# A change to a kernel

A Trainium2 kernel in raw Bass. Each change is traced through the code before it is run; then its result is given, and at the end why.

## The inputs

From the reference program:

~~~python
D_MODEL = 1024
BATCH = 1
SEQ = 256
DEPTH = 1
EPS = 1e-6
ROPE_THETA = 10000.0
Q_BLOCK = 128
A_HEADS = 8
A_HEAD_DIM = 64
A_WIDTH = A_HEADS * A_HEAD_DIM
MOBA_BLOCK = 256
MOBA_TOPK = 3
B_HEADS = 8
B_NOPE = 64
B_ROPE = 32
B_QK = B_NOPE + B_ROPE
B_V = 64
B_Q_RANK = 384
B_KV_RANK = 256
B_WIDTH = B_HEADS * B_V
D_FF = 4 * D_MODEL
IN_SPLITS = (A_WIDTH, A_WIDTH, A_WIDTH, B_Q_RANK, B_KV_RANK, B_ROPE, D_MODEL, D_MODEL)
IN_WIDTH = sum(IN_SPLITS)
kernel_name = "hybrid_gated_moba_mla_block"
_drawn_inputs = setup_inputs
def setup_inputs(seed: int = 0) -> dict:
    key = jax.random.key(seed)
    ks = jax.random.split(key, 15)
    def dense(k, fan_in, shape):
        return jax.random.normal(k, shape, jnp.float32) * fan_in ** -0.5
    def gain(k, shape):
        return 1.0 + 0.02 * jax.random.normal(k, shape, jnp.float32)
    return {
        "x": jax.random.normal(ks[0], (BATCH, SEQ, D_MODEL), jnp.float32),
        "g_mix": gain(ks[1], (DEPTH, D_MODEL)),
        "w_in": dense(ks[2], D_MODEL, (DEPTH, D_MODEL, IN_WIDTH)),
        "b_gate": 0.02 * jax.random.normal(ks[3], (DEPTH, 2, D_MODEL), jnp.float32),
        "g_cq": gain(ks[4], (DEPTH, B_Q_RANK)),
        "w_q_up": dense(ks[5], B_Q_RANK, (DEPTH, B_Q_RANK, B_HEADS * B_QK)),
        "g_ckv": gain(ks[6], (DEPTH, B_KV_RANK)),
        "w_kv_up": dense(ks[7], B_KV_RANK, (DEPTH, B_KV_RANK, B_HEADS * (B_NOPE + B_V))),
        "w_o_a": dense(ks[8], A_WIDTH, (DEPTH, A_WIDTH, D_MODEL)),
        "w_o_b": dense(ks[9], B_WIDTH, (DEPTH, B_WIDTH, D_MODEL)),
        "w_out": dense(ks[10], D_MODEL, (DEPTH, D_MODEL, D_MODEL)),
        "g_mlp": gain(ks[11], (DEPTH, D_MODEL)),
        "w_ff1": dense(ks[12], D_MODEL, (DEPTH, D_MODEL, D_FF)),
        "w_ff2": dense(ks[13], D_FF, (DEPTH, D_FF, D_MODEL)),
        "g_final": gain(ks[14], (D_MODEL,)),
    }
def setup_inputs(seed=0):
    import zlib
    import numpy as np
    out = dict(_drawn_inputs(seed))
    spreads = {}
    factors = {'g_mix': 8.0, 'b_gate': 8.0, 'g_cq': 8.0, 'g_ckv': 8.0, 'g_mlp': 9.054, 'g_final': 8.278}
    for name, (base, spread) in spreads.items():
        noise = np.random.default_rng([zlib.crc32(name.encode()), seed]).standard_normal(out[name].shape)
        drawn = base * np.exp(spread * noise) if base else spread * noise
        out[name] = jnp.asarray(drawn.astype(out[name].dtype))
    for name, factor in factors.items():
        out[name] = (out[name] * factor).astype(out[name].dtype)
    return out
~~~

## The kernel

This version passes the check below. Parts that the changes do not touch are left out, as marked.

~~~python
from contextlib import ExitStack
import numpy as np
import concourse.bass as bass
from concourse import mybir
F32 = mybir.dt.float32
F32R = mybir.dt.float32r
BF16 = mybir.dt.bfloat16
ALU = mybir.AluOpType
ACT = mybir.ActivationFunctionType
AX_X = mybir.AxisListType.X
P = 128
SEQ, D = 256, 1024
TT = SEQ // P
KT = D // P
A_HEADS, A_DIM = 8, 64
A_WIDTH = A_HEADS * A_DIM
B_HEADS, B_NOPE, B_ROPE, B_V = 8, 64, 32, 64
B_QK = B_NOPE + B_ROPE
Q_RANK, KV_RANK = 384, 256
D_FF = 4 * D
EPS = 1e-6
ROPE_THETA = 10000.0
SCALE_A = float(A_DIM) ** -0.5
SCALE_B = float(B_QK) ** -0.5
MASKED = -3.0e38
ROOT_D = float(D) ** 0.5
QUART = 256
HALF = 512
COL_QA, COL_KA, COL_VA = 0, A_WIDTH, 2 * A_WIDTH
COL_CQ = 3 * A_WIDTH
COL_CKV = COL_CQ + Q_RANK
CKV_W = KV_RANK + B_ROPE
COL_GATE = COL_CKV + CKV_W
CQ, CKV, KA, QA, VA, QB0, QB1, KVB0, KVB1, GATE0 = range(10)
NGATE = 2 * D // HALF
CHUNKS = GATE0 + NGATE
SHAPE = {CQ: (Q_RANK, KT), CKV: (CKV_W, KT), KA: (HALF, KT), QA: (HALF, KT), VA: (HALF, KT),
         QB0: (4 * B_QK, 3), QB1: (4 * B_QK, 3), KVB0: (HALF, 2), KVB1: (HALF, 2)}
SHAPE.update({GATE0 + n: (HALF, KT) for n in range(NGATE)})
SLOTS = 4
SLOT_W = 2048
UNITS_OF = {}
_u = 0
for _c in range(CHUNKS):
    _n = 2 if SHAPE[_c][1] == KT else 1
    UNITS_OF[_c] = (_u, _n, SHAPE[_c][1] // _n)
    _u += _n
U_GATE = UNITS_OF[GATE0][0]
U_WO = _u
U_OUT = U_WO + 4
U_FF = U_OUT + 4
FF_CHUNKS = D_FF // HALF
UNITS = U_FF + 4 * FF_CHUNKS
AHEAD = SLOTS - 1
GROUPS = [(path, t, range(h, h + (4 >> t))) for path in range(2) for t in range(TT)
          for h in range(0, 8, 4 >> t)]
NG = len(GROUPS)
PAIRS = NG // 2
SCORE_SLOT = (3, 8, 12, 16, 21, 25)
TURN_SLOT = (7, 11, 15, 20, 24, 28)
VALUE_SLOT = (8, 12, 16, 21, 25, 29)
S_BANK = 4
S_HALF = HALF // 2
O_GROUP = [max(g for g in range(NG) if GROUPS[g][:2] == (path, t)) for path in range(2) for t in range(TT)]
T_BANK = (6, 4)
O_BANK = 7
QK_BANK = (7, 4, 5, 6)
Y_BANK = (2, 0, 2, 0)
WARM_UP = 36
ROW_BANK = (2, 3, 0, 1)
U_BANK = 4
S3, S1, S2, S4, A11, A12, A22, A21 = range(8)
LEFTS = 7 * P
B11, T1, B21, B22, T3, T2, T4 = range(7)
P1, P2, P3, P4, P5, P6, P7 = 5, 2, 1, 6, 0, 3, 7
PRODUCTS = ((P1, A11, B11), (P4, A22, T4), (P7, S3, T3), (P5, S1, T1), (P2, A12, B21), (P6, S2, T2), (P3, S4, B22))
FAST = FF_CHUNKS - 1
def rope_tables(dim):
    half = dim // 2
    inv = np.power(np.float32(ROPE_THETA), -np.arange(half, dtype=np.float32) / np.float32(half))
    ang = np.arange(SEQ, dtype=np.float32)[:, None] * inv.astype(np.float32)[None, :]
    cos, sin = np.cos(ang).astype(np.float32), np.sin(ang).astype(np.float32)
    c = np.concatenate([cos, cos], axis=1).reshape(TT, P, dim).transpose(1, 0, 2)
    s = np.concatenate([-sin, sin], axis=1).reshape(TT, P, dim).transpose(1, 0, 2)
    return np.ascontiguousarray(np.stack([c, s], axis=1))
def hybrid_block(nc, x, g_mix, w_in, b_gate, g_cq, w_q_up, g_ckv, w_kv_up, w_o_a, w_o_b, w_out,
                 g_mlp, w_ff1, w_ff2, g_final, rope_a, rope_b, out):
    x_v = x[0].rearrange("(t p) d -> p t d", p=P)
    out_v = out[0].rearrange("(t p) d -> p t d", p=P)
    w_in_v = w_in[0].rearrange("(k p) n -> p k n", p=P)
    w_q_v = w_q_up[0].rearrange("(k p) n -> p k n", p=P)
    w_kv_v = w_kv_up[0].rearrange("(k p) n -> p k n", p=P)
    w_o_v = [w_o_a[0].rearrange("(k p) n -> p k n", p=P), w_o_b[0].rearrange("(k p) n -> p k n", p=P)]
    w_out_v = w_out[0].rearrange("(k p) n -> p k n", p=P)
    w1_v = w_ff1[0].rearrange("(k p) n -> p k n", p=P)
    with ExitStack() as ctx:
        def sb(name, shape, dt):
            return ctx.enter_context(nc.sbuf_tensor(name, shape, dt))
        def sem(name):
            return ctx.enter_context(nc.semaphore(name))
# ... lines 101 to 110 left out
        prob = sb("prob", [P, 4, HALF], F32)
# ... lines 112 to 116 left out
        ident_h = sb("ident_h", [P, P], BF16)
        causal = sb("causal", [P, P], BF16)
# ... lines 119 to 123 left out
        negmax = sb("negmax", [P, NG, 4], F32)
        rowsum = sb("rowsum", [P, 4, 8], F32)
        rrow = sb("rrow", [P, 4, 8], F32)
# ... lines 127 to 135 left out
        ps = ctx.enter_context(nc.psum_tensor("ps", [P, 8, HALF], F32))
        N_MIX, N_CQ, N_CKV, N_MLP, N_FIN = 0, 2, 4, 6, 8
        R_QA, R_QB = 10, 12
# ... lines 139 to 143 left out
        oT_hi = lat_hi[:, :, :].rearrange("p (path k) s -> p path k s", path=2)
        oT_lo = lat_lo[:, :, :].rearrange("p (path k) s -> p path k s", path=2)
# ... lines 146 to 151 left out
        final_rows = qkT_b[:, 0, :, :].rearrange("p (t a) b -> p t (a b)", t=TT)
        x_landed = [sem(f"x_landed{t}") for t in range(TT)]
        gmix_landed = sem("gmix_landed")
        gcol_landed = sem("gcol_landed")
        tab_landed = sem("tab_landed")
        bias_landed = sem("bias_landed")
        grow_landed = sem("grow_landed")
        first_landed = sem("first_landed")
        raw_landed = [sem(f"raw_landed{s}") for s in range(SLOTS)]
        out_stored = sem("out_stored")
        zeroed = sem("zeroed")
        const_ready = sem("const_ready")
        whi_ready = sem("whi_ready")
        wlo_ready = sem("wlo_ready")
        chunk_half = sem("chunk_half")
        w2_used = sem("w2_used")
        x_turned = sem("x_turned")
        xT_hi_done = sem("xT_hi_done")
        xT_lo_done = sem("xT_lo_done")
        chunk_done = sem("chunk_done")
        act_read = sem("act_read")
        ssq_done = sem("ssq_done")
        var_done = sem("var_done")
        rstd_done = sem("rstd_done")
        lat_rows = sem("lat_rows")
        latT = sem("latT")
        latT_hi = sem("latT_hi")
        latT_lo = sem("latT_lo")
        rope_part = sem("rope_part")
        rows_dve = sem("rows_dve")
        rows_act = sem("rows_act")
        krope_done = sem("krope_done")
# ... lines 184 to 189 stand in the diff
        pT_ready = sem("pT_ready")
        pv_done = sem("pv_done")
        rrow_ready = sem("rrow_ready")
        p_scaled = sem("p_scaled")
        oT_hi_done = sem("oT_hi_done")
        oT_lo_done = sem("oT_lo_done")
        gate_lin = sem("gate_lin")
        gate_done = sem("gate_done")
        y_done = sem("y_done")
        m_part = sem("m_part")
        m_rows = sem("m_rows")
        m_turned = sem("m_turned")
        mT_hi = sem("mT_hi")
        mT_lo = sem("mT_lo")
        mix_done = sem("mix_done")
        res_done = sem("res_done")
        h_rows = sem("h_rows")
        h_turned = sem("h_turned")
        hT_hi = sem("hT_hi")
        hT_lo = sem("hT_lo")
        u_done = sem("u_done")
        u_act = sem("u_act")
        u_sq = sem("u_sq")
        u_turned = sem("u_turned")
        uT_hi_done = sem("uT_hi_done")
        uT_lo_done = sem("uT_lo_done")
        ff_done = sem("ff_done")
        w1_hi = sem("w1_hi")
        w1_lo = sem("w1_lo")
        w2_hi = sem("w2_hi")
        w2_lo = sem("w2_lo")
        last_hi = sem("last_hi")
# ... lines 222 to 251 left out
        def used(u):
            for c in range(CHUNKS):
                first, n, _ = UNITS_OF[c]
# ... lines 255 to 263 left out
        def bcast(ap, n):
            return ap.unsqueeze(1).broadcast_to([P, n, ap.shape[-1]])
        def unit_source(u):
            for c in range(CHUNKS):
                first, n, kts = UNITS_OF[c]
                if first <= u < first + n:
# ... lines 270 to 274 left out
                    col = {CQ: COL_CQ, CKV: COL_CKV, KA: COL_KA, QA: COL_QA, VA: COL_VA}.get(
                        c, COL_GATE + (c - GATE0) * HALF)
                    return w_in_v[:, k0:k0 + kts, col:col + w]
            if u < U_OUT:
                n, path = divmod(u - U_WO, 2)
                return w_o_v[path][:, :, n * HALF:(n + 1) * HALF]
# ... lines 281 to 289 left out
        def _(sp):
            def load_unit(u):
                s, src = u % SLOTS, unit_source(u)
                dst = raw[:, s, 0:unit_width(u)].rearrange("p (k n) -> p k n", k=src.shape[1])
                if u >= SLOTS:
                    sp.wait_ge(wlo_ready, 2 * (u - SLOTS) + 2)
                if u == 0:
                    half = src.shape[1] // 2
                    sp.dma_start(dst[:, 0:half, :], src[:, 0:half, :]).then_inc(first_landed, 16)
                    dst, src = dst[:, half:, :], src[:, half:, :]
                sp.dma_start(dst, src).then_inc(raw_landed[s], 16)
            def ff_slot(j):
                return raw[:, (U_FF + j) % SLOTS, :]
            def load_w1(c, p):
# ... lines 304 to 307 left out
                cols = c * HALF + p * 256
                sp.dma_start(ff_slot(p).rearrange("p (k n) -> p k n", k=KT),
                             w1_v[:, :, cols:cols + 256]).then_inc(raw_landed[(U_FF + p) % SLOTS], 16)
# ... lines 311 to 351 left out
        def _(pool):
            pool.memset(ident[:, :], 0.0).then_inc(zeroed, 1)
            pool.memset(ident_h[:, :], 0.0).then_inc(zeroed, 1)
            pool.memset(causal[:, :], 0.0).then_inc(zeroed, 1)
            pool.memset(neg_half[:, :], -0.5).then_inc(zeroed, 1)
            pool.wait_ge(zeroed, 4)
            for m in (ident, ident_h):
                pool.affine_select(out=m[:, :], in_=m[:, :], compare_op=ALU.not_equal, fill=1.0, base=0,
                                   pattern=[[-1, P]], channel_multiplier=1).then_inc(const_ready, 1)
            pool.affine_select(out=causal[:, :], in_=causal[:, :], compare_op=ALU.is_ge, fill=MASKED, base=0,
                               pattern=[[-1, P]], channel_multiplier=1).then_inc(const_ready, 1)
            with nc.allow_non_contiguous_dma(reason="columns of gains, a few KB"):
# ... lines 364 to 369 left out
            def inverse_root(src, dst, w, width, rest=EPS):
                pool.tensor_scalar(var[:, dst:dst + w], src, 1.0 / width, rest, ALU.mult,
                                   ALU.add).then_inc(var_done, 1)
                n_var[0] += 1
                pool.wait_ge(var_done, n_var[0])
                pool.tensor_tensor(rstd[:, dst:dst + w], var[:, dst:dst + w], neg_half[:, 0:w],
# ... lines 376 to 378 left out
            def scaled(src, dst, factor):
                pool.tensor_scalar(rstd[:, dst:dst + TT], rstd[:, src:src + TT], factor, None,
# ... lines 381 to 394 left out
            pool.wait_ge(scored, NG // 2)
            pool.dma_start(g_mlp_row, g_mlp[0].partition_broadcast(P)).then_inc(grow_landed, 16)
            pool.dma_start(g_fin_row, g_final.partition_broadcast(P)).then_inc(grow_landed, 16)
            def sum_blocks(c, p):
# ... lines 399 to 401 left out
                pool.dma_start(raw[:, s, HALF:2 * HALF], rows_of[:, 0, 0:HALF], accum_op=ALU.add)\
                    .then_inc(t1_summed[p], 16)
                pool.wait_ge(t3_landed[p], 16 * c)
                pool.dma_start(t3_raw[:, p, :], rows_of[:, 1, HALF:D], accum_op=ALU.add)\
                    .then_inc(t3_summed[p], 16)
            for t in range(TT):
                first = ssq[:, SSQ_MLP + 2 * t:SSQ_MLP + 2 * t + 1]
                pool.wait_ge(ssq_done, 6 + 2 * t + 1)
                pool.tensor_scalar(var[:, 10:11], first, 1.0 / D, EPS, ALU.mult, ALU.add).then_inc(var_done, 1)
# ... lines 411 to 431 left out
        def _(act):
            def copy(dst, src, scale=1.0):
                return nc.scalar.activation(dst, src, ACT.Copy, scale=scale)
# ... lines 435 to 446 left out
            def squares(src, n, col, junk):
                nc.scalar.activation(junk, src, ACT.Square, accum_out=ssq[:, col:col + 1]).then_inc(ssq_done, 1)
# ... lines 449 to 451 left out
            def qkT_copy(e):
                act.wait_ge(qk_turned, e + 1)
                bank = QK_BANK[e % 4]
                src = ps[:, bank, :].rearrange("p (b s) -> p b s", b=4)
                if e < 4:
                    which, t = 1 - e // 2, e % 2
                    copy(qkT_a[:, which, :, t * P:(t + 1) * P], src).then_inc(qkT_ready, 1)
                else:
                    which, c, t = (e - 4) // 4, (e - 4) % 4 // 2, e % 2
                    copy(qkT_b[0:B_QK, which, 4 * c:4 * c + 4, t * P:(t + 1) * P],
                         src[0:B_QK, :, :]).then_inc(qkT_ready, 1)
            def up_rows(c, t):
                src = chunk(c, t).rearrange("p (h n) -> p h n", h=4)
                slot = 2 * ((c - QB0) % 2) + t
                dst = rows[:, slot, 0:4 * B_QK].rearrange("p (h n) -> p h n", h=4)
                if c >= KVB0:
# ... lines 468 to 471 left out
                    copy(v_b[:, t, h * B_V:(h + 4) * B_V].rearrange("p (h n) -> p h n", h=4),
                         src[:, :, B_NOPE:B_NOPE + B_V], r)
# ... lines 474 to 477 left out
                copy(dst[:, :, 0:B_NOPE], src[:, :, 0:B_NOPE], r).then_inc(rows_act, 1)
# ... lines 479 to 481 left out
            with nc.allow_non_contiguous_dma(reason="a column of gains, 4 KB"):
                act.dma_start(gcol[:, 0:KT], g_mix[0].rearrange("(k p) -> p k", p=P)).then_inc(gmix_landed, 16)
            act.wait_ge(zeroed, 4)
            nc.scalar.activation(rrow[:, 0, 0:TT], neg_half[:, :], ACT.Exp)
# ... lines 486 to 505 left out
            for t in range(TT):
                squares(cq_rows[:, t, :], Q_RANK, N_CQ + t, prob[:, 2 + t, 0:Q_RANK])
# ... lines 508 to 512 left out
            act.wait_ge(lat_rows, 4)
            for t in range(TT):
                squares(ckv_rows[:, t, :], KV_RANK, N_CKV + t, prob[:, 2 + t, 0:KV_RANK])
            high_unit(7)
            act.wait_ge(gcol_landed, 32)
            for k in range(5):
                if k % 2 == 0:
                    act.wait_ge(latT, k // 2 + 1)
                copy(lat_hi[:, k, :], ps[:, 4 + k // 2, (k % 2) * SEQ:(k % 2 + 1) * SEQ],
                     gcol[:, KT + k:KT + k + 1]).then_inc(latT_hi, 1)
            high_unit(8)
            high_unit(9)
            high_unit(10)
            qkT_copy(0)
            qkT_copy(1)
            high_unit(11)
            high_unit(12)
            qkT_copy(2)
            qkT_copy(3)
            for t in range(TT):
                copy(v_a[:, t, :], chunk(VA, t), rstd[:, N_MIX + t:N_MIX + t + 1]).then_inc(act_read, 1)
            high_unit(13)
            up_both(QB0)
            high_unit(14)
            up_both(QB1)
            high_unit(15)
            qkT_copy(4)
            qkT_copy(5)
            up_both(KVB0)
            high_unit(16)
            qkT_copy(6)
            qkT_copy(7)
# ... lines 545 to 551 stand in the diff
                    col = g % 2 * S_HALF + i // 2 * keys
                    e = nc.scalar.activation(prob[:, g % 2, i * keys:(i + 1) * keys],
                                             ps[:, S_BANK + i % 2, col:col + keys], ACT.Exp,
                                             bias=negmax[:, g, i:i + 1],
                                             accum_out=rowsum[:, 2 * path + t, h:h + 1])
                e.then_inc(p_ready, 1)
            def tanh_rows(q):
                for t in range(TT):
                    act.wait_ge(gate_lin, TT * q + t + 1)
                    nc.scalar.activation(gates[:, t, q * HALF:(q + 1) * HALF],
                                         gates[:, t, q * HALF:(q + 1) * HALF], ACT.Tanh,
                                         scale=0.5).then_inc(gate_done, 1)
            def oT_high(j):
                path, t = divmod(j, 2)
                act.wait_ge(pv_done, O_GROUP[j] + 1)
                copy(oT_hi[:, path, :, t * P:(t + 1) * P],
                     ps[:, O_BANK, :].rearrange("p (b s) -> p b s", b=4)).then_inc(oT_hi_done, 1)
            def pT_copy(g):
                act.wait_ge(p_turned, g + 1)
                if g >= 2:
                    act.wait_ge(pv_done, g - 1)
                copy(prob[:, 2 + g % 2, :], ps[:, T_BANK[g % 2], :]).then_inc(pT_ready, 1)
            up_both(KVB1)
            qkT_copy(8)
            qkT_copy(9)
            high(U_GATE + AHEAD, 0)
            qkT_copy(10)
            qkT_copy(11)
            high(U_GATE + AHEAD, 1)
            for pair in range(PAIRS):
                if 2 * pair - 1 in O_GROUP:
                    oT_high(O_GROUP.index(2 * pair - 1))
                exps(2 * pair)
                exps(2 * pair + 1)
                high(U_GATE + AHEAD + 1 + pair, 0)
                pT_copy(2 * pair)
                pT_copy(2 * pair + 1)
                high(U_GATE + AHEAD + 1 + pair, 1)
                if pair in (2, 4):
                    tanh_rows(pair // 2 - 1)
            oT_high(3)
            tanh_rows(NGATE - 2)
            high_unit(U_GATE + AHEAD + 1 + PAIRS)
# ... lines 595 to 608 left out
            def res_squares(i, done, col):
                act.wait_ge(done, i + 1)
                t, n = divmod(i, 2)
                squares(xs[:, t, n * HALF:(n + 1) * HALF], HALF, col + i, prob[:, i, :])
# ... lines 613 to 625 left out
            def relu(c, p):
                act.wait_ge(u_done, c * 2 + p + 1)
                nc.scalar.activation(prob[:, p, :], ps[:, 4 + p, :], ACT.Relu).then_inc(u_act, 1)
# ... lines 629 to 654 left out
            def relu_square(c, p):
                act.wait_ge(u_done, c * 2 + p + 1)
                nc.scalar.activation(prob[:, p, :], ps[:, U_BANK, :], ACT.Relu).then_inc(u_act, 1)
                act.wait_ge(u_act, c * 2 + p + 1)
                nc.scalar.activation(rows[:, 2 * p + 1, :], prob[:, p, :], ACT.Square).then_inc(u_sq, 1)
# ... lines 660 to 713 left out
            def final_act(t, n):
# ... lines 715 to 719 left out
                cols = slice(n * HALF, (n + 1) * HALF)
                copy(final_rows[:, t, cols], final_rows[:, t, cols],
# ... lines 722 to 730 left out
            squares(xs[:, 1, HALF:HALF + QUART], QUART, SSQ_FIN + 3, prob[:, 3, 0:QUART])
# ... lines 732 to 736 left out
        def _(dve):
# ... lines 738 to 750 left out
            def rotate(src, dst, tab, t, r, heads, dim, tmp_a, tmp_b, done, before):
# ... lines 752 to 754 left out
                shape = dict(h=heads)
                a = tmp_a.rearrange("p (h n) -> p h n", **shape)
                b = tmp_b.rearrange("p (h n) -> p h n", **shape)
                cos, sin = bcast(tab[:, 0, t, :], heads), bcast(tab[:, 1, t, :], heads)
                nc.vector.scalar_tensor_tensor(out=a, in0=src, scalar=r, in1=cos, op0=ALU.mult, op1=ALU.mult)
                nc.vector.scalar_tensor_tensor(out=b[:, :, 0:half], in0=src[:, :, half:dim], scalar=r,
                                               in1=sin[:, :, 0:half], op0=ALU.mult, op1=ALU.mult)
                nc.vector.scalar_tensor_tensor(out=b[:, :, half:dim], in0=src[:, :, 0:half], scalar=r,
# ... lines 763 to 766 left out
                nc.vector.tensor_tensor(dst, a, b, ALU.add).then_inc(done, 1)
            def rotate_a(c):
                for t in range(TT):
                    src = chunk(c, t).rearrange("p (h n) -> p h n", h=A_HEADS)
                    col = (N_MIX if c == KA else R_QA) + t
                    slot = 2 * (c - KA) + t
                    rotate(src, rows[:, slot, :].rearrange("p (h n) -> p h n", h=A_HEADS), tab_a, t,
                           rstd[:, col:col + 1], A_HEADS, A_DIM, prob[:, 0, :],
                           prob[:, 1, :], rows_dve, slot)
            def rotate_qb(c):
                for t in range(TT):
                    src = chunk(c, t).rearrange("p (h n) -> p h n", h=4)[:, :, B_NOPE:B_QK]
                    slot = 2 * (c - QB0) + t
                    dve.wait_ge(rows_act, slot + 1)
                    dst = rows[:, slot, 0:4 * B_QK].rearrange("p (h n) -> p h n", h=4)[:, :, B_NOPE:B_QK]
                    rotate(src, dst, tab_b, t, rstd[:, R_QB + t:R_QB + t + 1], 4, B_ROPE,
                           prob[:, 0, 0:4 * B_ROPE], prob[:, 1, 0:4 * B_ROPE], rows_dve, 4 + slot)
            def spread_kb(c):
                for t in range(TT):
                    slot = 2 * (c - KVB0) + t
                    dve.wait_ge(qk_turned, 4 + slot + 1)
                    dst = rows[:, slot, 0:4 * B_QK].rearrange("p (h n) -> p h n", h=4)[:, :, B_NOPE:B_QK]
                    nc.vector.tensor_copy(dst, bcast(k_rope[:, t, :], 4)).then_inc(rows_dve, 1)
# ... lines 790 to 798 left out
            for u in range(1, 7):
                low_unit(u)
            dve.wait_ge(tab_landed, 32)
            dve.wait_ge(rstd_done, RSTD_MIX)
            for t in range(TT):
                dve.wait_ge(lat_rows, 3 + t)
                rotate(chunk(CKV, t)[:, KV_RANK:CKV_W].rearrange("p (h n) -> p h n", h=1),
                       k_rope[:, t:t + 1, :], tab_b, t, rstd[:, N_MIX + t:N_MIX + t + 1], 1, B_ROPE,
                       k_tmp[:, 0, :], k_tmp[:, 1, :], krope_done, t)
            low_unit(7)
            dve.wait_ge(gcol_landed, 32)
            for k in range(5):
                dve.wait_ge(latT_hi, min(k // 2 * 2 + 2, 5))
                nc.vector.scalar_tensor_tensor(out=lat_lo[:, k, :],
                                               in0=ps[:, 4 + k // 2, (k % 2) * SEQ:(k % 2 + 1) * SEQ],
                                               scalar=gcol[:, KT + k:KT + k + 1],
                                               in1=lat_hi[:, k, :].bitcast(F32),
                                               op0=ALU.mult, op1=ALU.subtract).then_inc(latT_lo, 1)
            low_unit(8)
            rotate_a(KA)
            low_unit(9)
            low_unit(10)
            dve.wait_ge(rstd_done, RSTD_QA)
            rotate_a(QA)
            low_unit(11)
            low_unit(12)
            low_unit(13)
            dve.wait_ge(rstd_done, RSTD_QB)
            rotate_qb(QB0)
            low_unit(14)
            rotate_qb(QB1)
            low_unit(15)
# ... lines 831 to 845 stand in the diff
                r = rrow[:, 2 * path + t, heads[0]:heads[0] + n]
                dve.wait_ge(p_ready, g + 1)
                nc.vector.reciprocal(r, rowsum[:, 2 * path + t, heads[0]:heads[0] + n]).then_inc(rrow_ready, 1)
                dve.wait_ge(rrow_ready, g + 1)
                p = prob[:, g % 2, :].rearrange("p (h k) -> p h k", h=n)
                nc.vector.tensor_tensor(p, p, r.unsqueeze(2).broadcast_to([P, n, keys]),
                                        ALU.mult).then_inc(p_scaled, 1)
            def oT_low(j):
                path, t = divmod(j, 2)
                dve.wait_ge(oT_hi_done, j + 1)
                nc.vector.tensor_tensor(oT_lo[:, path, :, t * P:(t + 1) * P],
                                        ps[:, O_BANK, :].rearrange("p (b s) -> p b s", b=4),
                                        oT_hi[:, path, :, t * P:(t + 1) * P].bitcast(F32),
                                        ALU.subtract).then_inc(oT_lo_done, 1)
            def gate_rows(q):
                for t in range(TT):
                    g = gates[:, t, q * HALF:(q + 1) * HALF]
                    nc.vector.scalar_tensor_tensor(out=g, in0=chunk(GATE0 + q, t),
                                                   scalar=rstd[:, N_MIX + t:N_MIX + t + 1], in1=g,
                                                   op0=ALU.mult, op1=ALU.add).then_inc(gate_lin, 1)
# ... lines 866 to 872 stand in the diff
                p_scale(2 * pair + 1)
                low_unit(U_GATE + AHEAD + 1 + pair)
                if pair % 2 == 1:
                    if pair == 1:
                        dve.wait_ge(bias_landed, 32)
                    gate_rows(pair // 2)
            oT_low(3)
            low_unit(U_GATE + AHEAD + 1 + PAIRS)
            gate_rows(NGATE - 1)
            def gated(i):
                t, n = divmod(i, 2)
                if i:
                    dve.wait_ge(m_rows, i)
                for path in range(2):
                    q = 2 * path + n
                    dve.wait_ge(gate_done, TT * q + t + 1)
                    dve.wait_ge(y_done, 2 * i + path + 1)
                    m = nc.vector.scalar_tensor_tensor(out=prob[:, path, :],
                                                       in0=gates[:, t, q * HALF:(q + 1) * HALF],
                                                       scalar=1.0, in1=ps[:, Y_BANK[i] + path, :],
                                                       op0=ALU.add, op1=ALU.mult)
                m.then_inc(m_part, 1)
                dve.wait_ge(m_part, i + 1)
                nc.vector.tensor_tensor(rows[:, i, :], prob[:, 0, :], prob[:, 1, :], ALU.add)\
                    .then_inc(m_rows, 1)
            def turned_low(j, hi_done, ready, t, half, scale):
                dve.wait_ge(hi_done, j + 1)
                nc.vector.scalar_tensor_tensor(out=xT_lo[:, 4 * half:4 * half + 4, t * P:(t + 1) * P],
                                               in0=ps[:, 4 + j, :].rearrange("p (b s) -> p b s", b=4),
                                               scalar=scale,
                                               in1=xT_hi[:, 4 * half:4 * half + 4, t * P:(t + 1) * P].bitcast(F32),
                                               op0=ALU.mult, op1=ALU.subtract).then_inc(ready, 1)
# ... lines 905 to 917 left out
            def residual(i, done, ready):
# ... lines 919 to 921 left out
                nc.vector.tensor_tensor(xr, ps[:, ROW_BANK[i], :], xr, ALU.add).then_inc(ready, 1)
# ... lines 923 to 956 left out
            def block_sums(c, p, first=False):
# ... lines 958 to 963 left out
                nc.vector.tensor_tensor(t2, b12, b22, ALU.add).then_inc(t_part, 1)
                dve.wait_ge(t_part, c * 2 + p - 1)
                nc.vector.tensor_tensor(t4, t2, b21, ALU.add).then_inc(t24_ready, 1)
# ... lines 967 to 991 left out
            def left_sums(c, p):
# ... lines 993 to 995 left out
                nc.vector.tensor_tensor(r[:, S3:S1 + 1, :], r[:, A11:A22 + 1:2, :], bcast(r[:, A21, :], 2),
                                        ALU.subtract).then_inc(s_part, 1)
                dve.wait_ge(s_part, n + 1)
                nc.vector.tensor_tensor(r[:, S2, :], r[:, S1, :], r[:, A11, :], ALU.add).then_inc(s_part, 1)
# ... lines 1000 to 1009 left out
            def add_rows0(t):
# ... lines 1011 to 1014 left out
                for n in range(2):
                    xr = xs[:, t, n * HALF:(n + 1) * HALF]
                    nc.vector.tensor_tensor(xr, ps[:, ROW_BANK[2 * t + n], :], xr, ALU.add).then_inc(rows0_read, 1)
            def combine_banks():
# ... lines 1019 to 1021 left out
                nc.vector.tensor_tensor(c11, ps[:, P2, :], c11, ALU.add).then_inc(bank_read, 1)
# ... lines 1023 to 1025 left out
                nc.vector.scalar_tensor_tensor(out=q_sum, in0=ps[:, P5, :], scalar=-1.0, in1=v_sum, op0=ALU.mult,
                                               op1=ALU.add).then_inc(bank_read, 1)
                nc.vector.scalar_tensor_tensor(out=c12, in0=ps[:, P3, :], scalar=-1.0, in1=c12, op0=ALU.mult,
                                               op1=ALU.add).then_inc(bank_read, 1)
                nc.vector.tensor_tensor(c21, ps[:, P4, :], c21, ALU.add).then_inc(bank_read, 1)
                dve.wait_ge(bank_read, 5)
                nc.vector.tensor_tensor(c21, ps[:, P7, :], c21, ALU.add).then_inc(bank_read, 1)
                nc.vector.scalar_tensor_tensor(out=c22, in0=ps[:, P7, :], scalar=-1.0, in1=c22, op0=ALU.mult,
                                               op1=ALU.add).then_inc(bank_read, 1)
            def combine_rows():
                c11, c12, c21, c22 = (xs[:, t, n * HALF:(n + 1) * HALF] for t in range(TT) for n in range(2))
                dve.wait_ge(bank_read, 7)
                nc.vector.tensor_tensor(c11, c11, p1_copy, ALU.add).then_inc(comb_part, 1)
                nc.vector.tensor_tensor(c12, c12, q_sum, ALU.add).then_inc(comb_part, 1)
                nc.vector.tensor_tensor(c21, c21, v_sum, ALU.subtract).then_inc(comb_part, 1)
                nc.vector.tensor_tensor(c22, c22, q_sum, ALU.add).then_inc(comb_part, 1)
                dve.wait_ge(comb_part, 4)
            def square(c, p):
                dve.wait_ge(u_act, c * 2 + p + 1)
                nc.vector.scalar_tensor_tensor(out=prob[:, 2 + p, :], in0=ps[:, 4 + p, :], scalar=0.0,
                                               in1=prob[:, p, :], op0=ALU.max, op1=ALU.mult)\
# ... lines 1047 to 1095 left out
            def gain(n):
                cols = slice(n * HALF, (n + 1) * HALF)
                dve.wait_ge(fin_res, n + 1)
                nc.vector.tensor_tensor(final_rows[:, 0, cols], xs[:, 0, cols], g_fin_row[:, cols],
                                        ALU.mult).then_inc(fin_gain, 1)
            def sum_three(t, a, b, c):
                nc.vector.scalar_tensor_tensor(out=var[:, N_FIN + t:N_FIN + t + 1], in0=ssq[:, a:a + 1], scalar=b,
                                               in1=ssq[:, c:c + 1], op0=ALU.add, op1=ALU.add).then_inc(fin_sum, 1)
# ... lines 1104 to 1115 left out
            nc.vector.tensor_tensor(tail, ps[:, U_BANK, 0:QUART], tail, ALU.add).then_inc(fin_res, 1)
            dve.wait_ge(fin_res, 5)
            nc.vector.scalar_tensor_tensor(out=prob[:, 0, 0:QUART], in0=tail, scalar=1.0, in1=tail,
# ... lines 1119 to 1129 left out
        def _(pe):
            def product(dst, a_hi, a_lo, b_hi, b_lo, start, stop):
                nc.tensor.matmul(dst, a_hi, b_hi, start=start, stop=False)
                nc.tensor.matmul(dst, a_hi, b_lo, start=False, stop=False)
                return nc.tensor.matmul(dst, a_lo, b_hi, start=False, stop=stop)
            def turn(bank, srcs, width, done):
                for b, src in enumerate(srcs):
                    m = nc.tensor.transpose(ps[0:width, bank, b * P:(b + 1) * P], src, ident[:, :])
# ... lines 1138 to 1167 left out
            def turn_qk(e):
                slot = e % 4
                pe.wait_ge(rows_dve, e + 1)
                if e >= 4:
                    pe.wait_ge(rows_act, e - 4 + 1)
                    pe.wait_ge(qkT_ready, e - 3)
                    turn(QK_BANK[e % 4], blocks(rows[:, slot, 0:4 * B_QK], B_QK), B_QK, qk_turned)
                else:
                    turn(QK_BANK[e % 4], blocks(rows[:, slot, :]), P, qk_turned)
# ... lines 1177 to 1181 left out
                turn(5, [tiles[k][:, t, :] for k in (2, 3) for t in range(TT)], P, latT)
                turn(6, [tiles[k][:, t, :] for k in (4,) for t in range(TT)], P, latT)
            pe.wait_ge(const_ready, 3)
            for _ in range(WARM_UP):
                nc.tensor.matmul(ps[:, 0, 0:P], ident_h[:, :], causal[:, :], start=True, stop=True)
            for t in range(TT):
                pe.wait_ge(x_landed[t], 16)
            for b in range(4):
                turn(4 + b, [xs[:, t, k * P:(k + 1) * P] for k in (2 * b, 2 * b + 1) for t in range(TT)],
                     P, x_turned)
            for k in range(KT):
                pe.wait_ge(xT_lo_done, k + 1)
                proj(CQ, k)
            proj_all(CKV)
            proj_all(KA, 0, 6)
            turn_latents()
            proj_all(KA, 6)
            proj_all(QA, 0, 6)
            pe.wait_ge(latT_lo, 2)
            turn_qk(0)
            turn_qk(1)
            proj_all(QA, 6)
            proj_all(VA, 0, 6)
            pe.wait_ge(latT_lo, 5)
            turn_qk(2)
            turn_qk(3)
            proj_all(VA, 6)
            proj_all(QB0)
            proj_all(QB1)
            turn_qk(4)
            turn_qk(5)
            proj_all(KVB0)
# ... lines 1214 to 1235 stand in the diff
                    dst = ps[:, S_BANK + i % 2, i // 2 * keys:(i // 2 + 1) * keys]
                    if path == 0:
                        b = h % 2 * A_DIM
# ... lines 1239 to 1246 stand in the diff
                if g == 0:
                    pe.wait_ge(qkT_ready, 12)
                elif g % 2 == 0:
                    pe.wait_ge(pT_ready, g - 1)
                turn(T_BANK[g % 2], blocks(prob[:, g % 2, :]), P, p_turned)
            def values(g):
                path, t, heads = GROUPS[g]
                pe.wait_ge(pT_ready, g + 1)
                if g == 0:
                    pe.wait_ge(act_read, 2)
                if g == NG // 2:
                    pe.wait_ge(rows_act, 8)
                if g - 1 in O_GROUP:
                    pe.wait_ge(oT_lo_done, O_GROUP.index(g - 1) + 1)
                v = (v_a, v_b)[path]
                for i in range(0, len(heads), 2):
                    for kb in range(t + 1):
                        for j in (i, i + 1):
                            h, b = heads[j], j * (t + 1) + kb
                            m = nc.tensor.matmul(ps[h % 2 * 64:h % 2 * 64 + 64, O_BANK, h // 2 * P:(h // 2 + 1) * P],
                                                 v[:, kb, h * 64:(h + 1) * 64],
                                                 prob[:, 2 + g % 2, b * P:(b + 1) * P],
                                                 start=(kb == 0), stop=(kb == t))
                m.then_inc(pv_done, 1)
            for slot in range(NGATE * KT):
# ... lines 1272 to 1279 stand in the diff
                    values(g + 1)
                if slot in SCORE_SLOT:
                    scores(SCORE_SLOT.index(slot))
                if slot in TURN_SLOT:
                    g = 2 * TURN_SLOT.index(slot)
                    turn_p(g)
                    turn_p(g + 1)
                proj(GATE0 + slot // KT, slot % KT)
            def mixer_out(i):
                t, n = divmod(i, 2)
                for path in range(2):
                    u = U_WO + 2 * n + path
                    if t == 0:
                        pe.wait_ge(wlo_ready, 2 * u + 2)
                    if path == 0:
                        if i == 0:
                            pe.wait_ge(oT_lo_done, 4)
                            pe.wait_ge(gate_lin, TT * (NGATE - 1))
                        elif i == 1:
                            pe.wait_ge(gate_lin, TT * NGATE)
                        else:
                            pe.wait_ge(m_part, i - 1)
                    for k in range(4):
                        m = product(ps[:, Y_BANK[i] + path, :], oT_hi[:, path, k, t * P:(t + 1) * P],
                                    oT_lo[:, path, k, t * P:(t + 1) * P],
                                    whi[:, u % SLOTS, k * HALF:(k + 1) * HALF],
                                    wlo[:, u % SLOTS, k * HALF:(k + 1) * HALF], k == 0, k == 3)
                    m.then_inc(y_done, 1)
            def turn_m(i):
                pe.wait_ge(m_rows, i + 1)
                if i == 0:
                    pe.wait_ge(p_ready, NG)
                turn(4 + i, blocks(rows[:, i, :]), P, m_turned)
            def out_proj(i, k0, k1):
                t, n = divmod(i, 2)
                for k in range(k0, k1):
                    u = U_OUT + 2 * n + k // 4
                    if t == 0 and k % 4 == 0:
# ... lines 1318 to 1345 left out
            def mlp_in(p):
                s = (U_FF + p) % SLOTS
                four = ps[:, U_BANK, :].rearrange("p (b s) -> p b s", b=4)
                for f, dst in enumerate((four[:, 0:4:3, :], four[:, 1:3, :])):
                    for k in range(KT):
                        w = slice(k * 256 + f * P, k * 256 + (f + 1) * P)
                        h_hi, h_lo = (h[:, k, :].rearrange("p (t s) -> p t s", t=TT) for h in (xT_hi, xT_lo))
                        m = product(dst, whi[:, s, w], wlo[:, s, w], h_hi, h_lo, k == 0, k == KT - 1)
                return m
            def mlp_out_rows(t, p):
                s = (U_FF + 2 + p) % SLOTS
                for f in range(2):
                    a = (slice(None), 2 * p + f, slice(t * P, (t + 1) * P))
                    for n in range(2):
                        w = slice(f * D + n * HALF, f * D + (n + 1) * HALF)
# ... lines 1361 to 1363 left out
            def mlp_out_last(t, p, n):
# ... lines 1365 to 1367 left out
                for part in range(1 + halves):
                    for f in range(2):
                        w = slice(f * D + n * HALF, f * D + (n + 1) * HALF)
                        bank, cols = ROW_BANK[2 * t + n], slice(0, HALF)
                        if halves:
                            w = slice(w.start + part * QUART, w.start + (part + 1) * QUART)
                            bank, cols = (bank, U_BANK)[part], slice(0, QUART)
                        b = ((A11, A21), (A12, A22))[f][t]
                        a = slice(b * P, (b + 1) * P)
                        m = product(ps[:, bank, cols], left_hi_of[p][:, a], left_lo_of[p][:, a], whi[:, s, w],
# ... lines 1378 to 1385 left out
            def mlp_products(c, p, first=False, end=False):
# ... lines 1387 to 1389 left out
                for bank, a, b in PRODUCTS:
                    if first and bank in ROW_BANK:
                        pe.wait_ge(rows0_read, ROW_BANK.index(bank) + 1)
                    a = slice(a * P, (a + 1) * P)
                    if b < T3:
                        w = slice(b * HALF, (b + 1) * HALF)
# ... lines 1396 to 1398 left out
                    else:
                        w = slice((b - T2) * HALF, (b - T2 + 1) * HALF)
# ... lines 1401 to 1403 left out
            def mlp_in_rows(t, p, k0=0, k1=KT):
                s = (U_FF + p) % SLOTS
                for k in range(k0, k1):
                    w = slice(k * 256, (k + 1) * 256)
# ... lines 1408 to 1411 left out
            def turn_u(t):
                pe.wait_ge(u_sq, t + 1)
                turn(6 + t, blocks(prob[:, 2 + t, :]), P, u_turned)
# ... lines 1415 to 1486 left out
~~~

## The check

Each version is built for the chip and then run in the instruction-level simulator with its race detector on. The run must end, and the outputs must be finite and agree with the reference within bounds. A version can fail by a data race, a semaphore race, a deadlock, NaN or inf, wrong values, a read of memory that it has not written, or a refusal by the build. The simulator fills memory that was never written with NaN and refuses most reads of bytes that still belong to an earlier tile.

## Change 1, to the kernel above

~~~diff
--- before.py
+++ after.py
@@ -184,6 +184,7 @@
         qk_turned = sem("qk_turned")
         qkT_ready = sem("qkT_ready")
         scored = sem("scored")
+        masked = sem("masked")
         max_ready = sem("max_ready")
         p_ready = sem("p_ready")
         p_turned = sem("p_turned")
@@ -545,7 +546,7 @@
             def exps(g):
                 path, t, heads = GROUPS[g]
                 keys = P * (t + 1)
-                act.wait_ge(max_ready, g // 2 + 1)
+                act.wait_ge(max_ready, g + 1)
                 if g >= 2:
                     act.wait_ge(p_turned, g - 1)
                 for i, h in enumerate(heads):
@@ -831,15 +832,18 @@
             dve.wait_ge(krope_done, 2)
             spread_kb(KVB0)
             low_unit(16)
-            def row_max(pair):
-                heads = GROUPS[2 * pair][2]
-                n = len(heads)
-                top = negmax[:, 2 * pair:2 * pair + 2, 0:n]
-                dve.wait_ge(scored, pair + 1)
-                nc.vector.tensor_reduce(top.rearrange("p g (j b) -> p b (g j)", b=2) if n == 4 else
-                                        top.rearrange("p g b -> p b g"),
-                                        ps[:, S_BANK:S_BANK + 2, :].rearrange("p b (j k) -> p b j k", j=n),
-                                        AX_X, ALU.max, negate=True).then_inc(max_ready, 1)
+            def row_max(g):
+                path, t, heads = GROUPS[g]
+                keys, n = P * (t + 1), len(heads) // 2
+                src = ps[:, S_BANK:S_BANK + 2, g % 2 * S_HALF:(g % 2 + 1) * S_HALF]\
+                    .rearrange("p b (j k) -> p b j k", j=n)
+                diag = src[:, :, :, t * P:keys]
+                mask = causal[:, :].unsqueeze(1).unsqueeze(1).broadcast_to([P, 2, n, P])
+                dve.wait_ge(scored, g // 2 + 1)
+                nc.vector.tensor_tensor(diag, diag, mask, ALU.add).then_inc(masked, 1)
+                dve.wait_ge(masked, g + 1)
+                nc.vector.tensor_reduce(negmax[:, g, 0:2 * n].rearrange("p (j b) -> p b j", b=2), src, AX_X,
+                                        ALU.max, negate=True).then_inc(max_ready, 1)
             def p_scale(g):
                 path, t, heads = GROUPS[g]
                 keys, n = P * (t + 1), len(heads)
@@ -866,7 +870,8 @@
             spread_kb(KVB1)
             low_unit(U_GATE + AHEAD)
             for pair in range(PAIRS):
-                row_max(pair)
+                row_max(2 * pair)
+                row_max(2 * pair + 1)
                 if 2 * pair - 1 in O_GROUP:
                     oT_low(O_GROUP.index(2 * pair - 1))
                 p_scale(2 * pair)
@@ -1214,22 +1219,14 @@
             turn_qk(6)
             turn_qk(7)
             proj_all(KVB1)
-            def masks(pair):
-                t = GROUPS[2 * pair][1]
+            def scores(pair):
+                path, t, _ = GROUPS[2 * pair]
                 keys = P * (t + 1)
+                heads = [h for g in (2 * pair, 2 * pair + 1) for h in GROUPS[g][2]]
                 if pair == 0:
                     pe.wait_ge(qkT_ready, 11)
                 else:
                     pe.wait_ge(pT_ready, 2 * pair)
-                n = HALF // keys
-                for b in range(2):
-                    dst = ps[:, S_BANK + b, :].rearrange("p (j k) -> p j k", j=n)[:, :, t * P:keys]
-                    nc.tensor.matmul(dst, ident_h[:, :], bcast(causal[:, :], n), start=True, stop=False,
-                                     skip_group_check=True)
-            def scores(pair):
-                path, t, _ = GROUPS[2 * pair]
-                keys = P * (t + 1)
-                heads = [h for g in (2 * pair, 2 * pair + 1) for h in GROUPS[g][2]]
                 if pair == NG // 4:
                     pe.wait_ge(qkT_ready, 12)
                 for i, h in enumerate(heads):
@@ -1239,8 +1236,7 @@
                         q, k = (qkT_a[b:b + A_DIM, w, h // 2, :] for w in range(2))
                     else:
                         q, k = (qkT_b[0:B_QK, w, h, :] for w in range(2))
-                    m = nc.tensor.matmul(dst, q[:, t * P:(t + 1) * P], k[:, 0:keys], start=False, stop=True,
-                                         skip_group_check=True)
+                    m = nc.tensor.matmul(dst, q[:, t * P:(t + 1) * P], k[:, 0:keys], start=True, stop=True)
                 m.then_inc(scored, 1)
             def turn_p(g):
                 pe.wait_ge(p_scaled, g + 1)
@@ -1272,8 +1268,6 @@
                 if slot in (1, 2):
                     turn_qk(6 + 2 * slot)
                     turn_qk(7 + 2 * slot)
-                if slot in SCORE_SLOT:
-                    masks(SCORE_SLOT.index(slot))
                 if slot in VALUE_SLOT:
                     g = 2 * VALUE_SLOT.index(slot)
                     values(g)
~~~

### Trace

1. Hunks in order.
   - Hunk 1 adds semaphore `masked`.
   - Hunk 2: `exps(g)` waits `max_ready >= g + 1` instead of `g // 2 + 1`.
   - Hunk 3: `row_max` goes from per pair to per group. It adds a DVE add of `causal` in place in PSUM banks 4 and 5 (`S_BANK = 4`), then a reduce into `negmax[:, g, ...]`.
   - Hunk 4: the DVE loop calls `row_max` twice per pair.
   - Hunk 5: PE `masks` goes, and its waits move into `scores`.
   - Hunk 6: score matmuls use `start=True, stop=True`.
   - Hunk 7: the `masks` calls go.

2. Sizes. `GROUPS` gives, per path, 2 groups of 4 heads (t=0) and 4 groups of 2 heads (t=1). So `NG = 12` and `PAIRS = 6`. A score lands at bank `4 + i % 2`, columns `i // 2 * keys`. For t=0, i runs 0..7 and each bank holds 4×128 columns. For t=1, i runs 0..3 and each bank holds 2×256. Group g therefore takes half `g % 2` (256 columns) of both banks. The two groups of a pair share banks 4 and 5.

3. Does `start=True` on every score spoil a neighbour? Pair 0 writes bank 4 four times, each clearing has_written bits across the bank. The Trainium skill's PSUM page says `first_mm` clears bits and not data, and then overwrites the named elements. Nothing accumulates here any more, so the earlier columns keep their values. This closes.

4. Were waits lost with `masks`? Removed were `qkT_ready >= 11` at pair 0 and `pT_ready >= 2 * pair` afterwards. Both reappear in `scores`, ahead of the first matmul. `qkT_ready >= 11` covers copies 0..10, including e=9 (bank 4) and e=10 (bank 5). For pair 1, `pT_ready >= 2` means groups 0 and 1 have been through exp, scaling and turning. The old scores have then been consumed, and bank 4 as `T_BANK[1]` has been read by `pT_copy(1)`. The wait for 12 at `NG // 4 = 3` stays.

5. Semaphore counts. `masked` rises once per group and DVE waits `g + 1`: 1, 2, ... 12. `max_ready` rises once per group, and ACT waits 1, 2, ... 12. `scored` rises once per pair; `row_max(0)` and `row_max(1)` wait for 1, and `row_max(11)` waits for 6. DVE does both maxima of a pair before `p_scale(2 * pair)`, which waits `p_ready`. ACT's `exps(2 * pair)` needs only the first maximum. No cycle shows in these lines.

6. Operands of the new add. `diag` for g=0 is [P, 2, 2, 128], fp32 in PSUM. `mask` is `causal`, bf16 in SBUF, broadcast to the same shape. Only one tensor input is in PSUM, and the PSUM output is 4 bytes wide, so the VectorE rules hold. For t=1, `diag` is [P, 2, 1, 128] at columns 128..255 of the half, the correct diagonal block. `causal` is written by the Pool engine. PE waited `const_ready >= 3` before its warm-up, and DVE's `scored` wait follows PE's work, so the read is ordered. The sum of −3.0e38 and a score stays finite.

7. Is the reduce held back from the add on the same engine? VectorE needs a wait for a read after write. `.then_inc(masked, 1)` followed by `dve.wait_ge(masked, g + 1)` supplies it.

8. Does the reduce write each head's maximum to the right slot? `src` has order [p, b, j, k], so results stream as (b, j). The output view is `"p (j b) -> p j b"`. With n=2 the stream b0j0, b0j1, b1j0, b1j1 fills slots 0, 1, 2, 3. But `exps` reads slot i as j = i // 2, b = i % 2, so slots 1 and 2 are exchanged. The removed code had put b first (`"p b (g j)"`, `"p b g"`). With n=1 the linear order survives, but the shapes are [P, 1, 2] against [P, 2, 1]. Whether the builder insists on equal shapes is not in the printed lines.

9. What does the exchange do to values? A common bias cancels in the normalisation as long as nothing overflows. But `g_mix` carries a factor of 8, so q and k entries are near 8 in size. A product over 64 dimensions times 1/8 has a spread near 64. The maxima of two different heads, especially in early rows with few keys, can then differ by more than 88. Exp either overflows to inf, or all underflow and the reciprocal of a zero sum gives inf and then NaN. The exchange is therefore a real fault, in t=0 groups.

10. Are ACT and DVE ordered on banks 4 and 5? DVE issues `row_max(0)`, then `row_max(1)` with no wait on ACT between them: its waits are `scored >= 1` (already met) and `masked >= 2` (its own). ACT's `exps(0)` is released by `max_ready >= 1`, before `row_max(1)` has run. It then reads `ps[:, S_BANK + i % 2, col:col + keys]`, banks 4 and 5, columns 0..255. At the same time `row_max(1)` reads and writes banks 4 and 5, columns 256..511, over all 128 partitions.

11. Do disjoint columns save it? The Trainium skill's PSUM page says no: two engines in one bank and quadrant at once raise `PSUM_COLLISION`, disjoint columns and reads against reads included, and guarding must be by bank and quadrant. The old `max_ready` wait of `g // 2 + 1` followed a single reduce over the whole pair, so ACT began when DVE had left both banks. Other lines show the same care: `dve.wait_ge(latT_hi, min(k // 2 * 2 + 2, 5))` waits until ACT has finished both tiles of a bank.

12. Could some other wait order them? `exps(g)` for g ≥ 2 also waits `p_turned >= g - 1`. At pair 1, `exps(2)` needs `p_turned >= 1`, and `exps(3)` needs 2. Both come from pair 0 and say nothing of `row_max(3)`. At pair 5, `exps(10)` against `row_max(11)` is equally open. `exps(2 * pair + 1)` is safe, since by then both maxima are done.

13. Weighing. The unordered bank access arises in every pair. In pair 0 it meets `exps(0)` at i=0, ahead of the first exponent with an exchanged bias (i=1). The inf from step 9 comes next, and a shape refusal at build remains possible without printed support. The forecast is a race on PSUM banks 4 and 5 between `exps(2 * pair)` and `row_max(2 * pair + 1)`.

Verdict before the run: it fails with a data race (chance of passing: 4 in 100).

### Result

The version failed with a data race.

~~~text
PsumBankConflict: PSUM bank conflict (core 0): Activation READ(ps) and the earlier DVE WRITE(ps) both use PSUM bank 4, partitions 0-31, and nothing orders them: the earlier instruction is DVE instruction #96 and engine Activation is only synchronized with DVE instructions through #95.
Prior Instruction I-1101 : DVE TensorTensor wait:S[scored]>=1 out=[dt.float32@ps_set+2304:[[4096, 128], [512, 2], [1, 256]]] in=[dt.float32@ps_set+2304:[[4096, 128], [512, 2], [1, 256]], dt.bfloat16@causal_set:[[128, 128], [0, 2], [0, 2], [1, 128]]] op=AluOpType.add  update:S[masked]++1
Current Instruction I-491 : ACT Activation wait:S[max_ready]>=1 out=[dt.float32@prob_set:[[2048, 128], [1, 128]], dt.float32@rowsum_set:[[32, 128], [1, 1]]] in=[dt.float32@ps_set+2048:[[4096, 128], [1, 128]], dt.float32@negmax_set:[[48, 128], [1, 1]], 1, 0] func=ActivationFunctionType.Exp 
~~~

## Trying a fix

Step 10 found it: ACT I-491 is `exps(0)`, reading bank 4 from offset 2048 after `max_ready>=1`, synchronized through DVE #95; DVE #96, I-1101, is `row_max(1)`'s add at 2304. The changed `exps` wait must cover both maxima of its pair.

~~~diff
--- before.py
+++ after.py
@@ -547,5 +547,5 @@
                 path, t, heads = GROUPS[g]
                 keys = P * (t + 1)
-                act.wait_ge(max_ready, g + 1)
+                act.wait_ge(max_ready, g // 2 * 2 + 2)
                 if g >= 2:
                     act.wait_ge(p_turned, g - 1)
~~~

ACT now waits for 2, 2, 4, 4, up to 12, so both adds and reduces of a pair precede its exponents. No cycle arises: DVE runs both maxima before `p_scale(2 * pair)`, and `oT_high` precedes `exps`. The next pair's adds follow `scored`, hence `pT_ready` and the old exponents. The remaining risk is the slot order that step 8 disputes: if the reduce's output view does not put b first, wrong values would now show. Chance of passing: 80 in 100.

The patched version passed the check.

The run confirms that ordering ACT after both maxima of a pair is enough in the simulator; the patched version was not run on a chip. The patch cures the fault and keeps the DVE mask. It gives up the overlap of `exps(2 * pair)` with `row_max(2 * pair + 1)`. Raising `max_ready` only in the odd group's `row_max`, with the wait `g // 2 + 1` restored, would give the same order.

## Why change 1 failed

The rule is from the Trainium skill's PSUM page: two engines need an order for each bank and quadrant, whatever the columns. Before the change, `g // 2 + 1` waited for the pair's single reduce, the only DVE access to that pair's scores in the two banks. A chip would be harmed where the accesses overlap: that page measures `PSUM_COLLISION` and mostly wrong data in colliding reads, though a write that collided only with a read landed intact.

The trace in hindsight. Steps 10 and 11 decided it. Step 13 named the very instruction, i = 0 of `exps(0)`.

Step 8 is false: it misquotes the output view. The added line reads `.rearrange("p (j b) -> p b j", b=2)`, so the stream order (b, j) fills each head's own slot and nothing is exchanged. For n = 1 the shapes agree, both [P, 2, 1], so the doubt about the builder falls too. The exchange of step 9 and the inf that step 13 expects next fall with it. The patched version keeps that line and passes, in agreement. Step 9's scale factor rests partly on left-out lines.

To carry over. When one wait per pair is split into one per group, check whether the groups still share a PSUM bank: an engine released by the first group must not meet another engine still working on the second in the same bank and quadrant, whatever the columns.
